# A change to a kernel

A Trainium2 kernel in Tile. Each change is traced through the code before it is run; then its result is given, and at the end why.

## The inputs

From the reference program:

~~~python
D_MODEL = 1024
BATCH = 1
SEQ = 1024
DEPTH = 1
CHUNK = 64
N_MEM = 256
MEM_HEADS = 4
MEM_HEAD_DIM = D_MODEL // MEM_HEADS
MIX_WIDTH = D_MODEL
HG_WIDTH = MIX_WIDTH // 2
HG_HEADS = 4
HG_HEAD_DIM = HG_WIDTH // HG_HEADS
SB_WIDTH = MIX_WIDTH - HG_WIDTH
SB_HEADS = 8
SB_HEAD_DIM = SB_WIDTH // SB_HEADS
SB_BLOCK = 128
D_FF = 2816
IN_COLS = 4 * HG_WIDTH + 3 * SB_WIDTH
EPS = 1e-6
kernel_name = "hybrid_hgrn2_stickbreaking_macaron_layer"
_drawn_inputs = setup_inputs
def setup_inputs(seed: int = 0) -> dict:
    key = jax.random.key(seed)
    ks = jax.random.split(key, 24)
    f32 = jnp.float32
    def w(k, shape, fan_in, gain=1.0):
        return (jax.random.normal(k, shape, f32) * (gain * fan_in ** -0.5)).astype(f32)
    def norm_gain(k, shape):
        return (1.0 + 0.02 * jax.random.normal(k, shape, f32)).astype(f32)
    return {
        "x": jax.random.normal(ks[0], (BATCH, SEQ, D_MODEL), f32),
        "mem": jax.random.normal(ks[1], (BATCH, N_MEM, D_MODEL), f32),
        "ffn1_norm": norm_gain(ks[2], (DEPTH, D_MODEL)),
        "ffn1_w_gu": w(ks[3], (DEPTH, D_MODEL, 2 * D_FF), D_MODEL),
        "ffn1_w_down": w(ks[4], (DEPTH, D_FF, D_MODEL), D_FF),
        "mix_norm": norm_gain(ks[5], (DEPTH, D_MODEL)),
        "w_in": w(ks[6], (DEPTH, D_MODEL, IN_COLS), D_MODEL),
        "hg_lb_raw": (0.5 * jax.random.normal(ks[7], (DEPTH + 1, HG_WIDTH), f32)).astype(f32),
        "hg_gnorm": norm_gain(ks[8], (DEPTH, HG_WIDTH)),
        "sb_gnorm": norm_gain(ks[9], (DEPTH, SB_WIDTH)),
        "w_out": w(ks[10], (DEPTH, MIX_WIDTH, D_MODEL), MIX_WIDTH),
        "mem_q_norm": norm_gain(ks[11], (DEPTH, D_MODEL)),
        "mem_kv_norm": norm_gain(ks[12], (DEPTH, D_MODEL)),
        "mem_w_q": w(ks[13], (DEPTH, D_MODEL, D_MODEL), D_MODEL),
        "mem_w_kv": w(ks[14], (DEPTH, D_MODEL, 2 * D_MODEL), D_MODEL),
        "mem_w_o": w(ks[15], (DEPTH, D_MODEL, D_MODEL), D_MODEL),
        "ffn2_norm": norm_gain(ks[16], (DEPTH, D_MODEL)),
        "ffn2_w_gu": w(ks[17], (DEPTH, D_MODEL, 2 * D_FF), D_MODEL),
        "ffn2_w_down": w(ks[18], (DEPTH, D_FF, D_MODEL), D_FF),
        "final_norm": norm_gain(ks[19], (D_MODEL,)),
    }
def setup_inputs(seed=0):
    import zlib
    import numpy as np
    out = dict(_drawn_inputs(seed))
    spreads = {}
    factors = {'ffn1_norm': 5.357,
     'mix_norm': 2.816,
     'hg_gnorm': 8.0,
     'sb_gnorm': 14.311,
     'mem_q_norm': 8.0,
     'mem_kv_norm': 8.0,
     'ffn2_norm': 8.0,
     'final_norm': 8.052}
    for name, (base, spread) in spreads.items():
        noise = np.random.default_rng([zlib.crc32(name.encode()), seed]).standard_normal(out[name].shape)
        drawn = base * np.exp(spread * noise) if base else spread * noise
        out[name] = __import__('jax').numpy.asarray(drawn.astype(out[name].dtype))
    for name, factor in factors.items():
        out[name] = (out[name] * factor).astype(out[name].dtype)
    return out
~~~

## The kernel

This version passes the check below. Parts that the changes do not touch are left out, as marked.

~~~python
from contextlib import ExitStack
import concourse.bass as bass
import concourse.tile as tile
from concourse import mybir
from concourse._compat import with_exitstack
F32 = mybir.dt.float32
F32R = mybir.dt.float32r
I32 = mybir.dt.int32
U32 = mybir.dt.uint32
AF = mybir.ActivationFunctionType
ALU = mybir.AluOpType
AX = mybir.AxisListType
PSUM = bass.MemoryType.PSUM
DRAM = bass.MemoryType.DRAM
P = 128
T = 1024
D = 1024
DC = D // P
H = 512
FF = 2816
FC = FF // P
# ... lines 22 to 25 left out
def hybrid_layer(ctx, tc, x, mem, ffn1_norm, ffn1_w_gu, ffn1_w_down, mix_norm, w_in, hg_lb_raw,
                 hg_gnorm, sb_gnorm, w_out, mem_q_norm, mem_kv_norm, mem_w_q, mem_w_kv, mem_w_o,
                 ffn2_norm, ffn2_w_gu, ffn2_w_down, final_norm, out):
    nc = tc.nc
    x, mem, out = x[0], mem[0], out[0]
    ffn1_w_gu, ffn1_w_down, ffn2_w_gu, ffn2_w_down = ffn1_w_gu[0], ffn1_w_down[0], ffn2_w_gu[0], ffn2_w_down[0]
    w_in, w_out, mem_w_q, mem_w_kv, mem_w_o = w_in[0], w_out[0], mem_w_q[0], mem_w_kv[0], mem_w_o[0]
    def pool(stack, name, bufs=1, space=None, side=None):
        kw = {} if space is None else {"space": space}
        if side:
            kw["side"] = side
        return stack.enter_context(tc.tile_pool(name=name, bufs=bufs, reuse_waits="tile", **kw))
    const = pool(ctx, "const")
    small = pool(ctx, "small")
    wraw = pool(ctx, "wraw", 2)
    xp = pool(ctx, "xp")
    hp = pool(ctx, "hp")
    dram = pool(ctx, "spill", 1, DRAM)
    ident = const.tile([P, P], F32, name="ident")
# ... lines 45 to 70 stand in the diff
    lb = const.tile([P, 4], F32, name="lb")
    oml = const.tile([P, 4], F32, name="oml")
    def load_gains(grow):
        for r0, v in ((GF1, ffn1_norm[0]), (GMIX, mix_norm[0]), (GMQ, mem_q_norm[0]), (GMKV, mem_kv_norm[0]),
# ... lines 75 to 81 stand in the diff
        lo = pl.tile(shape, F32R, name=tag + "l")
        nc.scalar.activation(hi, src, AF.Copy)
        nc.vector.tensor_tensor(lo, src, hi.bitcast(F32), op=ALU.subtract)
        return hi, lo
    def load_cols(pl, w, cols, width=P, k0=0, kn=DC):
        n = len(cols) * width
        raw = wraw.tile([P, kn, n], F32, name="wraw")
        wv = w.rearrange("(k p) c -> p k c", p=P)
        for i, c0 in enumerate(cols):
            nc.sync.dma_start(out=raw[:, :, i * width:(i + 1) * width], in_=wv[:, k0:k0 + kn, c0:c0 + width])
        return split(pl, "w", raw, [P, kn, n])
    def load_rows(pl, w, r0, tag="w"):
        raw = wraw.tile([P, D], F32, name="wraw")
        nc.sync.dma_start(out=raw, in_=w[r0:r0 + P, :])
        return split(pl, tag, raw, [P, D])
    def mm3(ps, lhs, rhs, start, stop):
        (lh, ll), (rh, rl) = lhs, rhs
        nc.tensor.matmul(ps, lh, rh, start=start, stop=False)
        nc.tensor.matmul(ps, lh, rl, start=False, stop=False)
        nc.tensor.matmul(ps, ll, rh, start=False, stop=stop)
    def proj_steps(ps, unit, h, order=range(DC)):
        wh, wl = unit
        for n, k in enumerate(order):
            mm3(ps, (wh[:, k, :], wl[:, k, :]), h[k], n == 0, n == DC - 1)
            yield
    def proj(ps, unit, h, order=range(DC)):
        for _ in proj_steps(ps, unit, h, order):
            pass
    def interleave(main, steps, fill, units):
        done = 0
        for i, _ in enumerate(main):
            while done < (i + 1) * units // steps:
                done += 1
# ... lines 115 to 123 stand in the diff
        nc.vector.tensor_scalar(b, ms.bitcast(I32), 1, None, op0=ALU.logical_shift_right)
        nc.vector.tensor_scalar(y.bitcast(I32), b, -1.0, RSQRT_SEED, op0=ALU.mult, op1=ALU.add)
        for _ in range(3):
            nc.vector.tensor_tensor(u, y, y, op=ALU.mult)
            nc.vector.scalar_tensor_tensor(u, u, -0.5, ms, op0=ALU.mult, op1=ALU.mult)
# ... lines 129 to 192 stand in the diff
                ps = columns(scaled, hf, c)
                g = G[:, GF1 + c:GF1 + c + 1]
                hi = hp.tile([P, H], F32R, name=f"hh{c}_{hf}")
# ... lines 196 to 202 stand in the diff
                xT[c, hf] = xp.tile([P, H], F32, name=f"x{c}_{hf}")
                if c % 2:
# ... lines 205 to 210 stand in the diff
        for r in range(2):
            nc.vector.tensor_tensor(e0[:, 4 * r:4 * r + 4], G[:, GLB + 4 * r:GLB + 4 * r + 4], mx, op=ALU.subtract)
        nc.scalar.activation(e0, e0, AF.Exp)
        nc.vector.tensor_tensor(mx, e0[:, 0:4], e0[:, 4:8], op=ALU.add)
# ... lines 215 to 221 stand in the diff
                wsl = (w[0][:, d * P:(d + 1) * P], w[1][:, d * P:(d + 1) * P])
# ... lines 223 to 276 stand in the diff
        ps = psp.tile([P, H], F32, name=tag)
        for t in range(4):
            nc.tensor.matmul(ps[:, n * t:n * (t + 1)], sq[:, t * P:(t + 1) * P], halves if pair else ones,
                             start=True, stop=True)
        y = rsqrt(ps[:, 0:4 * n], 4 * n, 1.0 / dim)
        yield
        yield
        bc = psp.tile([P, H], F32, name=tag)
        for t in range(4):
            for e in range(n):
                w = P // n
                nc.tensor.matmul(bc[e * w:(e + 1) * w, t * P:(t + 1) * P],
                                 y[:, n * t + e:n * t + e + 1].broadcast_to([P, w]), ident, start=True, stop=True)
        yield
        return bc
    def sb_proj(p, r):
        for n, c0 in (("q", 2048 + P * p), ("k", 2560 + P * p)):
# ... lines 294 to 307 stand in the diff
                    mm3(ps[:, q, :], lhs, (wh[:, k % 4, :], wl[:, k % 4, :]), k == 0, k == DC - 1)
# ... lines 309 to 331 stand in the diff
        halfway = {}
        later = []
        def z_steps(hf, e, g):
            rows = slice(64 * e, 64 * e + 64)
            for t in (2 * g, 2 * g + 1):
                width = (t + 1) * P
                carry = None
                qs = slice(t % 4 * P, t % 4 * P + P)
                qh, ql = r["q", t // 4]
                for s0 in ((0,) if width <= H else (H, 0)):
                    n = min(width - s0, H)
                    nn = max(n, 2 * P)
                    kh, kl = r["k", s0 // H]
                    z = psz.tile([P, H], F32, name="z")
                    mm3(z[:, 0:nn], (qh[rows, qs], ql[rows, qs]), (kh[rows, 0:nn], kl[rows, 0:nn]), True, True)
                    om = sbp.tile([P, H], F32, name="om", bufs=2)
                    b = b_tile()
                    nc.scalar.activation(om[:, 0:n], z[:, 0:n], AF.Sigmoid, scale=-0.125)
                    nc.scalar.activation(b[:, 0:n], z[:, 0:n], AF.Sigmoid, scale=0.125)
                    if carry is None:
                        dg = slice(n - P, n)
                        for a, fill in ((om, 1.0), (b, 0.0)):
                            nc.gpsimd.affine_select(out=a[:, dg], in_=a[:, dg], compare_op=ALU.is_gt, fill=fill,
                                                    base=0, pattern=[[-1, P]], channel_multiplier=1)
                    rev = om[:, n - 1::-1]
                    nc.vector.tensor_tensor_scan(rev, rev, rev, 1.0 if carry is None else carry,
                                                 op0=ALU.mult, op1=ALU.bypass)
                    nc.vector.tensor_tensor(b[:, 0:n - 1], b[:, 0:n - 1], om[:, 1:n], op=ALU.mult)
                    if carry is not None:
                        nc.vector.tensor_tensor(b[:, n - 1:n], b[:, n - 1:n], carry, op=ALU.mult)
# ... lines 362 to 364 left out
        def turn(hf, e, g, jj):
            diag = jj == g
            tr = pst.tile([P, H], F32, name="tr")
            offs = {2 * jj: 2 * P if diag else 0, 2 * jj + 1: 0 if diag else 2 * P}
            for j in (2 * jj, 2 * jj + 1):
                for t in (2 * g, 2 * g + 1):
# ... lines 371 to 373 left out
                    nc.tensor.transpose(tr[:, c0:c0 + P], w[hf, e, t, j // 4][:, j % 4 * P:j % 4 * P + P], ident)
            lo = P if diag else 0
            wh = sbp.tile([P, H], F32R, name="wh", bufs=2)
            wl = sbp.tile([P, H], F32R, name="wl", bufs=2)
# ... lines 378 to 380 left out
            nc.scalar.activation(wh[:, lo:H], tr[:, lo:H], AF.Copy)
            nc.vector.tensor_tensor(wl[:, lo:H], tr[:, lo:H], wh[:, lo:H].bitcast(F32), op=ALU.subtract)
            return wh, wl, offs
        def values(hf, e, g, jj, turned):
            wh, wl, offs = turned
            for j in (2 * jj, 2 * jj + 1):
                ws = slice(offs[j], offs[j] + 2 * P)
                vv = r["v", jj][:, j % 2, e * P:(e + 1) * P]
# ... lines 389 to 391 left out
        def finish_head(hf, e):
            o = halfway[hf, e]
            rows = slice(64 * e, 64 * e + 64)
            other = slice(64 - 64 * e, 128 - 64 * e)
            low = sbp.tile([P, H], F32R, name="wh", bufs=2)
            nc.scalar.activation(low[other, :], o[other, :], AF.Copy)
            yield
            nc.tensor.matmul(o, swap[other, :], low[other, :], start=False, stop=True, skip_group_check=True)
            if e == 0:
                halfway["sq", hf] = msc.tile([P, H], F32, name="sq")
                halfway["ob", hf] = msc.tile([P, H], F32, name="ob")
            sq, ob = halfway["sq", hf], halfway["ob", hf]
            nc.scalar.activation(sq[rows, :], o[rows, :], AF.Square)
            nc.scalar.activation(ob[rows, :], o[rows, :], AF.Copy, scale=G[rows, GSB + p:GSB + p + 1])
            yield
            if e == 1:
                bc = yield from head_rms(pst, "tr", sq, True, 64)
                mixed[4 + p, hf] = xp.tile([P, H], F32, name=f"x{4 + p}_{hf}")
                nc.vector.tensor_tensor(mixed[4 + p, hf], ob, bc, op=ALU.mult)
        yield from z_steps(*groups[0])
        for i, (hf, e, g) in enumerate(groups):
            if g % 2 == 0:
                halfway[hf, e] = None
            nxt = z_steps(*groups[i + 1]) if i + 1 < len(groups) else iter(())
            turned = {}
            for jj in range(g + 2):
                if jj <= g:
                    turned[jj] = turn(hf, e, g, jj)
# ... lines 420 to 422 left out
                    if next(nxt, 1) is None:
                        yield
                if jj >= 1:
                    if halfway[hf, e] is None:
                        for l in later:
                            for _ in l:
                                yield
                        later = []
                        halfway[hf, e] = pso.tile([P, H], F32, name="so")
                    values(hf, e, g, jj - 1, turned[jj - 1])
                    yield
            yield from nxt
            if g % 2:
                later.append(finish_head(hf, e))
        for l in later:
            yield from l
    SB_STEPS = 80
    def hg_proj(n, r):
# ... lines 441 to 464 stand in the diff
        sl = [slice(j * P, (j + 1) * P) for j in range(4)]
        A, tots = {}, {}
        def scores(hf):
            a = psz.tile([P, H], F32, name="z")
            k, q = r["hk", hf], r["hq", hf]
            for j in range(4):
                nc.tensor.matmul(a[:, sl[j]], k[:, sl[j]], q[:, sl[j]], start=True, stop=True)
            return a.rearrange("p (j t) -> p j t", j=4)
        for hf in range(2):
            A[hf] = hgp.tile([P, 4, P], F32, name="hA", bufs=2)
            a = scores(hf)
            q, f = r["hq", hf], r["hf", hf]
            nc.vector.tensor_tensor(A[hf], a, ident.unsqueeze(1).broadcast_to([P, 4, P]), op=ALU.mult)
            nc.vector.tensor_tensor(q, q, f, op=ALU.mult)
            tots[hf] = f
            yield
        for m in (1, 2, 4, 8, 16, 32, 64):
            for hf in range(2):
                a = scores(hf)
                nc.vector.copy_predicated(A[hf], masks[m].bitcast(U32).unsqueeze(1).broadcast_to([P, 4, P]), a)
                nb = H // (2 * m)
                tv = tots[hf].rearrange("p (b h) -> p b h", h=2)
                qv = r["hq", hf].rearrange("p (b h r) -> p b h r", h=2, r=m)[:, :, 1, :]
                kv = r["hk", hf].rearrange("p (b h r) -> p b h r", h=2, r=m)[:, :, 0, :]
                nc.vector.tensor_tensor(qv, qv, tv[:, :, 0:1].broadcast_to([P, nb, m]), op=ALU.mult)
                nc.vector.tensor_tensor(kv, kv, tv[:, :, 1:2].broadcast_to([P, nb, m]), op=ALU.mult)
                nt = r["hf", hf][:, 0:nb]
                nc.vector.tensor_tensor(nt, tv[:, :, 0], tv[:, :, 1], op=ALU.mult)
                tots[hf] = nt
                yield
        for hf in range(2):
            k = r["hk", hf]
            kt = psz.tile([P, H], F32, name="z")
            for j in range(4):
                nc.tensor.transpose(kt[:, sl[j]], k[:, sl[j]], ident)
            nc.scalar.activation(k, kt, AF.Copy)
# ... lines 501 to 503 left out
        for hf in range(2):
            o = pso.tile([P, H], F32, name="so")
            ds = psz.tile([P, H], F32, name="z")
            k, q = r["hk", hf], r["hq", hf]
            for j in range(4):
                iv = r["i", 2 * hf + j // 2][:, j % 2, :]
                nc.tensor.matmul(ds[:, sl[j]], k[:, sl[j]], iv, start=True, stop=True)
                nc.tensor.matmul(o[:, sl[j]], iv, A[hf][:, j, :], start=True, stop=state is None)
                if state is not None:
                    nc.tensor.matmul(o[:, sl[j]], state, q[:, sl[j]], start=False, stop=True)
                ns = hgp.tile([P, P], F32, name="S", bufs=2)
                if state is None:
                    nc.vector.tensor_copy(ns, ds[:, sl[j]])
                else:
                    nc.vector.scalar_tensor_tensor(ns, state, tots[hf][:, j:j + 1], ds[:, sl[j]], op0=ALU.mult, op1=ALU.add)
# ... lines 519 to 522 left out
            def post(hf, o):
                sq = msc.tile([P, H], F32, name="sq")
                nc.scalar.activation(sq, o, AF.Square)
                g = r["hg", hf]
                nc.vector.tensor_tensor(g, o, g, op=ALU.mult)
                yield
                bc = yield from head_rms(pst, "tr", sq, False, P)
                mixed[n, hf] = xp.tile([P, H], F32, name=f"x{n}_{hf}")
                nc.vector.tensor_tensor(mixed[n, hf], g, bc, op=ALU.mult)
            later.append(post(hf, o))
        for l in later:
            yield from l
    HG_STEPS = 30
    kT, vm = {}, {}
    def memory(kvp, wp, mp):
        ss = small.tile([P, 2], F32, name="ss2")
        tok = []
        mh = mp.tile([P, DC, NM], F32R, name="mh")
        ml = mp.tile([P, DC, NM], F32R, name="ml")
        for i in range(2):
            mt = mp.tile([P, D], F32, name="mt")
            nc.sync.dma_start(out=mt, in_=mem[i * P:(i + 1) * P, :])
            junk = wraw.tile([P, D], F32, name="wraw")
            nc.scalar.activation(junk, mt, AF.Square, accum_out=ss[:, i:i + 1])
            y = rsqrt(ss[:, i:i + 1], 1, 1.0 / D)
            nc.vector.tensor_scalar(mt, mt, y, None, op0=ALU.mult)
            for b in range(2):
                ps = psa.tile([P, H], F32, name="acc")
                for c in range(4):
                    nc.tensor.transpose(ps[:, c * P:(c + 1) * P], mt[:, (4 * b + c) * P:(4 * b + c + 1) * P], ident)
                for c in range(4):
                    g = G[:, GMKV + 4 * b + c:GMKV + 4 * b + c + 1]
                    dst = slice(i * P, (i + 1) * P)
                    src = ps[:, c * P:(c + 1) * P]
                    nc.scalar.activation(mh[:, 4 * b + c, dst], src, AF.Copy, scale=g)
                    nc.vector.scalar_tensor_tensor(ml[:, 4 * b + c, dst], src, g, mh[:, 4 * b + c, dst].bitcast(F32),
                                                   op0=ALU.mult, op1=ALU.subtract)
                yield
        mT = [(mh[:, c, :], ml[:, c, :]) for c in range(DC)]
        for c in range(0, DC, 2):
            ps = psa.tile([P, 2, NM], F32, name="acc")
            for i in range(2):
                unit = load_cols(wp, mem_w_kv, [(c + i) * P])
                yield from proj_steps(ps[:, i, :], unit, mT)
            kT[c // 2] = split(kvp, f"k{c // 2}", ps, [P, 2, NM])
        for c in range(4):
            units = [load_cols(wp, mem_w_kv, [D + c * NM], width=NM, k0=k0, kn=4) for k0 in (0, 4)]
            ps = psa.tile([P, 2, NM], F32, name="acc")
            for i in range(2):
                for k in range(DC):
                    wh, wl = units[k // 4]
                    mm3(ps[:, i, :], (mh[:, k, i * P:(i + 1) * P], ml[:, k, i * P:(i + 1) * P]),
                        (wh[:, k % 4, :], wl[:, k % 4, :]), k == 0, k == DC - 1)
# ... lines 576 to 578 left out
    mh_ = [[None] * DC, [None] * DC]
    def regroup(c, hf):
        hi = hp.tile([P, H], F32R, name=f"hh{c}_{hf}")
        lo = hp.tile([P, H], F32R, name=f"hl{c}_{hf}")
        nc.scalar.activation(hi, mixed[c, hf], AF.Copy)
        nc.vector.tensor_tensor(lo, mixed[c, hf], hi.bitcast(F32), op=ALU.subtract)
        mh_[hf][c] = (hi, lo)
        xT[c, hf] = xp.tile([P, H], F32, name=f"x{c}_{hf}")
        nc.sync.dma_start(out=xT[c, hf], in_=xs[c, hf])
    with ExitStack() as st:
        hgp = pool(st, "hgp", 1, side="right")
        msc = pool(st, "msc", 1, side="right")
        psa = pool(st, "psa", 3, PSUM)
        psz = pool(st, "psz", 2, PSUM)
# ... lines 593 to 600 stand in the diff
        for p in range(4):
            interleave(sb_attend(p, r), SB_STEPS, hg_proj(p, r), HG_PROJ_UNITS)
            if p < 3:
                nr = {}
                interleave(hg_attend(p, r), HG_STEPS, sb_proj(p + 1, nr), SB_PROJ_UNITS)
                r = nr
        sbs.close()
        kvs = ctx.enter_context(ExitStack())
        kvp = pool(kvs, "kvp", 1)
        kw = st.enter_context(ExitStack())
        kwp = pool(kw, "wkv", 2)
        mp = pool(kw, "mp", 1)
        def tail_fill():
            yield from memory(kvp, kwp, mp)
        for c in (4, 0, 5, 1, 6, 2, 7):
            for hf in range(2):
                regroup(c, hf)
# ... lines 618 to 631 stand in the diff
                for n, d in enumerate(ds_):
                    if hf == 0:
                        units.append(load_cols(wp, w_out, [d * P]))
# ... lines 635 to 642 stand in the diff
        pss = pool(st, "pss", 2, PSUM)
        psp = pool(st, "psp", 2, PSUM)
# ... lines 645 to 664 stand in the diff
            pr = {}
            def weights(t):
                sl = slice(t * P, (t + 1) * P)
                ps = pss.tile([P, NM], F32, name="s")
                for c in range(2):
                    qh, ql = q[n, hf][c]
                    mm3(ps, (qh[:, sl], ql[:, sl]), (kh[:, c, :], kl[:, c, :]), c == 0, c == 1)
                m = small.tile([P, 1], F32, name="cm", bufs=3)
                sm = small.tile([P, 1], F32, name="cs", bufs=3)
                pr[t] = cp.tile([P, NM], F32, name="p")
                nc.vector.reduce_max(m, ps, axis=AX.X)
                nc.vector.tensor_scalar(m, m, -0.0625, None, op0=ALU.mult)
                nc.scalar.activation(pr[t], ps, AF.Exp, bias=m, scale=0.0625, accum_out=sm)
                nc.vector.reciprocal(sm, sm)
                nc.vector.tensor_scalar(pr[t], pr[t], sm, None, op0=ALU.mult)
# ... lines 680 to 683 left out
            pt = [psp.tile([P, H], F32, name="pt") for _ in range(2)]
            for t in range(4):
                for c in range(2):
                    nc.tensor.transpose(pt[c][:, t * P:(t + 1) * P], pr[t][:, c * P:(c + 1) * P], ident)
# ... lines 688 to 691 left out
            pT = [split(fp, "f", pt[c], [P, H]) for c in range(2)]
            yield
            yield
            ov[n, hf] = []
            for v in range(2):
                ps = psq.tile([P, H], F32, name="q")
                vs = slice(v * P, (v + 1) * P)
                for c in range(2):
                    mm3(ps, (vh[:, c, vs], vl[:, c, vs]), pT[c], c == 0, c == 1)
                ov[n, hf].append(split(fp, "f", ps, [P, H]))
                yield
        def both(*gens):
            for g in gens:
                yield from g
        items = [(n, hf) for n in range(4) for hf in range(2)]
        for _ in q_proj(0, 0):
            pass
        for i, it in enumerate(items):
            fills = []
            if i + 1 < 8:
                fills.append(q_proj(*items[i + 1]))
            if i:
                fills.append(o_proj(*items[i - 1]))
# ... lines 715 to 729 stand in the diff
                for c in range(4):
                    nc.tensor.transpose(ps[:, c * P:(c + 1) * P], xT[4 * b + c, hf][:, t * P:(t + 1) * P], ident)
                ot = ap.tile([P, H], F32, name="a0h" if b else "a0l")
                if b:
                    nc.scalar.activation(ot, ps, AF.Copy, scale=y[:, t:t + 1])
                else:
# ... lines 736 to 743 stand in the diff
def kernel(**inputs):
    import numpy as np
    import concourse.bacc as bacc
    from concourse.bass_utils import run_bass_kernel_spmd
    nc = bacc.Bacc("TRN2", target_bir_lowering=False, num_devices=1)
    arrays, args = {}, []
    for name in _INS:
        a = np.ascontiguousarray(inputs[name])
        arrays[f"in_{name}_dram"] = a
        args.append(nc.dram_tensor(f"in_{name}_dram", a.shape, mybir.dt.from_np(a.dtype), kind="ExternalInput").ap())
    args.append(nc.dram_tensor("out_0_dram", (1, T, D), F32, kind="ExternalOutput").ap())
    with tile.TileContext(nc) as tc:
        hybrid_layer(tc, *args)
    r = run_bass_kernel_spmd(nc, [arrays], core_ids=[0])
    return r.results[0]["out_0_dram"]
~~~

## The check

Each version is built for the chip and then run in the instruction-level simulator with its race detector on. The run must end, and the outputs must be finite and agree with the reference within bounds. A version can fail by a data race, a semaphore race, a deadlock, NaN or inf, wrong values, a read of memory that it has not written, or a refusal by the build. The simulator fills memory that was never written with NaN and refuses most reads of bytes that still belong to an earlier tile. Tile gives a tile its slot at its first write; tiles of one tag take their slots in the order in which the code first writes them, while other ready work may be reordered; a deadlock over slots is found when the kernel is built.

## Change 1, to the kernel above

~~~diff
--- before.py
+++ after.py
@@ -45,26 +45,6 @@
     nc.gpsimd.memset(ident, 0.0)
     nc.gpsimd.affine_select(out=ident, in_=ident, compare_op=ALU.not_equal, fill=1.0, base=0,
                             pattern=[[-1, P]], channel_multiplier=1)
-    ones = const.tile([P, 1], F32, name="ones")
-    nc.gpsimd.memset(ones, 1.0)
-    halves = const.tile([P, 2], F32, name="halves")
-    nc.gpsimd.memset(halves, 0.0)
-    nc.gpsimd.memset(halves[0:64, 0:1], 1.0)
-    nc.gpsimd.memset(halves[64:128, 1:2], 1.0)
-    swap = const.tile([P, P], F32R, name="swap")
-    nc.scalar.activation(swap[:, 0:64], ident[:, 64:128], AF.Copy)
-    nc.scalar.activation(swap[:, 64:128], ident[:, 0:64], AF.Copy)
-    masks = {}
-    for m in (1, 2, 4, 8, 16, 32, 64):
-        mk = const.tile([P, P], F32, name=f"mask{m}")
-        nc.gpsimd.memset(mk, 0.0)
-        nc.gpsimd.memset(mk.rearrange("p (b h r) -> p b h r", h=2, r=m)[:, :, 1, :], 1.0)
-        nb = P // (2 * m)
-        nc.gpsimd.affine_select(out=mk, in_=mk, compare_op=ALU.is_ge, fill=0.0, base=0,
-                                pattern=[[-2 * m, nb], [0, 2 * m]], channel_multiplier=1)
-        nc.gpsimd.affine_select(out=mk, in_=mk, compare_op=ALU.is_ge, fill=0.0, base=m - 1,
-                                pattern=[[2 * m, nb], [0, 2 * m]], channel_multiplier=-1)
-        masks[m] = mk
     GF1, GMIX, GMQ, GMKV, GF2, GFIN, GHG, GSB, GLB = 0, 8, 16, 24, 32, 40, 48, 52, 56
     NG = 64
     G = const.tile([P, NG], F32, name="G")
@@ -75,7 +55,7 @@
                       (GF2, ffn2_norm[0]), (GFIN, final_norm), (GHG, hg_gnorm[0]), (GSB, sb_gnorm[0]), (GLB, hg_lb_raw[0]),
                       (GLB + 4, hg_lb_raw[1])):
             n = v.shape[0] // P
-            nc.sync.dma_start(out=grow[r0:r0 + n, :], in_=v.rearrange("(a p) -> a p", p=P))
+            nc.gpsimd.dma_start(out=grow[r0:r0 + n, :], in_=v.rearrange("(a p) -> a p", p=P))
     def split(pl, tag, src, shape=None, hi_src=None):
         shape = shape or [P, src.shape[-1]]
         hi = pl.tile(shape, F32R, name=tag + "h")
@@ -115,9 +95,9 @@
                 next(fill, None)
         for _ in fill:
             pass
-    def rsqrt(ss, n, scale):
+    def rsqrt(ss, n, scale, keep=""):
         ms = small.tile([P, n], F32, name=f"ms{n}")
-        y = small.tile([P, n], F32, name=f"y{n}", bufs=3)
+        y = small.tile([P, n], F32, name=f"y{n}{keep}", bufs=1 if keep else 3)
         u = small.tile([P, n], F32, name=f"u{n}")
         b = small.tile([P, n], I32, name=f"b{n}")
         nc.vector.tensor_scalar(ms, ss, scale, EPS, op0=ALU.mult, op1=ALU.add)
@@ -129,64 +109,67 @@
             nc.vector.scalar_tensor_tensor(y, u, 1.5, y, op0=ALU.add, op1=ALU.mult)
         return y
     xT = {}
-    def stats(hf, psn, tag, sqp):
-        acc = sqp.tile([P, H], F32, name="sqa")
-        nc.scalar.activation(acc, xT[0, hf], AF.Square)
-        for c in range(1, DC):
-            sq = sqp.tile([P, H], F32, name="sq", bufs=2)
-            nc.scalar.activation(sq, xT[c, hf], AF.Square)
-            nc.gpsimd.tensor_tensor(acc, acc, sq, op=ALU.add)
+    def arrive(c, hf, g0, sqp, acc, lift=True):
+        sq = sqp.tile([P, H], F32, name=f"sqa{hf}") if hf not in acc else sqp.tile([P, H], F32, name="sq", bufs=2)
+        nc.scalar.activation(sq, xT[c, hf], AF.Square)
+        if hf in acc:
+            nc.gpsimd.tensor_tensor(acc[hf], acc[hf], sq, op=ALU.add)
+        else:
+            acc[hf] = sq
+        if lift:
+            lift_chunk(c, hf, g0)
+    def lift_chunk(c, hf, g0):
+        g = G[:, g0 + c:g0 + c + 1]
+        hi = hp.tile([P, H], F32R, name=f"hh{c}_{hf}")
+        lo = hp.tile([P, H], F32R, name=f"hl{c}_{hf}")
+        nc.scalar.activation(hi, xT[c, hf], AF.Copy, scale=g)
+        nc.vector.scalar_tensor_tensor(lo, xT[c, hf], g, hi.bitcast(F32), op0=ALU.mult, op1=ALU.subtract)
+        hT[hf][c] = (hi, lo)
+    def inv_rms(hf, acc, psn, tag):
         ps = psn.tile([P, H], F32, name=tag)
         for t in range(4):
-            nc.tensor.matmul(ps[:, t:t + 1], acc[:, t * P:(t + 1) * P], ones, start=True, stop=True)
-        return rsqrt(ps[:, 0:4], 4, 1.0 / D)
-    def bcast(ps, y, n=4):
-        for t in range(n):
+            nc.tensor.matmul(ps[:, t:t + 1], acc[hf][:, t * P:(t + 1) * P], ones, start=True, stop=True)
+        return rsqrt(ps[:, 0:4], 4, 1.0 / D, f"h{hf}")
+    def spread(y, psn, tag, rp, name):
+        ps = psn.tile([P, H], F32, name=tag)
+        for t in range(4):
             nc.tensor.matmul(ps[:, t * P:(t + 1) * P], y[:, t:t + 1].broadcast_to([P, P]), ident,
                              start=True, stop=True)
-    def norm(hf, y, g0, psn, tag, sqp):
-        ps = psn.tile([P, H], F32, name=tag)
-        bcast(ps, y)
-        rs = sqp.tile([P, H], F32, name="rs")
+        rs = rp.tile([P, H], F32, name=name)
         nc.scalar.activation(rs, ps, AF.Copy)
-        h = []
-        for c in range(DC):
-            t = sqp.tile([P, H], F32, name="sq", bufs=2)
-            nc.vector.scalar_tensor_tensor(t, xT[c, hf], G[:, g0 + c:g0 + c + 1], rs, op0=ALU.mult, op1=ALU.mult)
-            hi = hp.tile([P, H], F32R, name=f"hh{c}_{hf}")
-            lo = hp.tile([P, H], F32R, name=f"hl{c}_{hf}")
-            nc.scalar.activation(hi, t, AF.Copy)
-            nc.vector.tensor_tensor(lo, t, hi.bitcast(F32), op=ALU.subtract)
-            h.append((hi, lo))
-        return h
+        return rs
+    hT = [[None] * DC, [None] * DC]
     f1 = ctx.enter_context(ExitStack())
-    f1_pools = pool(f1, "wf", 3), pool(f1, "wd", 3)
+    f1_pools = pool(f1, "wf", 3), pool(f1, "wd", 3), pool(f1, "psg", 4, PSUM)
     with ExitStack() as st:
         io = pool(st, "io", 1)
-        ps0 = pool(st, "ps0", 7, PSUM)
-        psn = pool(st, "psn0", 1, PSUM)
+        ps0 = pool(st, "ps0", 3, PSUM)
+        psn = pool(st, "psn0", 1, PSUM, "right")
         grow = io.tile([NG, P], F32, name="grow")
         tok = [io.tile([P, D], F32, name=f"xt{i}") for i in range(8)]
+        load_gains(grow)
         for i in range(8):
             (nc.sync if i % 2 == 0 else nc.scalar).dma_start(out=tok[i], in_=x[i * P:(i + 1) * P, :])
-            if i == 3:
-                load_gains(grow)
-        gp = psn.tile([P, H], F32, name="nm")
-        nc.tensor.transpose(gp[:, 0:NG], grow, ident[0:NG, 0:NG])
-        nc.vector.tensor_copy(G, gp[:, 0:NG])
         def columns(src, hf, c):
             ps = ps0.tile([P, H], F32, name="tp")
             for i in range(4):
                 nc.tensor.transpose(ps[:, i * P:(i + 1) * P], src[i][:, c * P:(c + 1) * P], ident)
             return ps
-        hcur = [[], []]
-        for hf in range(2):
-            ss = small.tile([P, 4], F32, name="ss4")
-            scaled = []
+        sums = []
+        for hf in range(2):
+            ss = small.tile([P, 4], F32, name="ss4", bufs=2)
             for i in range(4):
-                scaled.append(io.tile([P, D], F32, name="xsc", bufs=4))
-                nc.scalar.activation(scaled[i], tok[4 * hf + i], AF.Square, accum_out=ss[:, i:i + 1])
+                junk = io.tile([P, D], F32, name="xsc", bufs=4)
+                nc.scalar.activation(junk, tok[4 * hf + i], AF.Square, accum_out=ss[:, i:i + 1])
+            sums.append(ss)
+        for hf in range(2):
+            ss = sums[hf]
+            scaled = [io.tile([P, D], F32, name="xsc", bufs=4) for _ in range(4)]
             y = rsqrt(ss, 4, 1.0 / D)
+            if hf == 0:
+                gp = psn.tile([P, H], F32, name="nm")
+                nc.tensor.transpose(gp[:, 0:NG], grow, ident[0:NG, 0:NG])
+                nc.vector.tensor_copy(G, gp[:, 0:NG])
             for i in range(4):
                 nc.vector.tensor_scalar(scaled[i], tok[4 * hf + i], y[:, i:i + 1], None, op0=ALU.mult)
             for c in range(DC):
@@ -196,7 +179,7 @@
                 lo = hp.tile([P, H], F32R, name=f"hl{c}_{hf}")
                 nc.scalar.activation(hi, ps, AF.Copy, scale=g)
                 nc.vector.scalar_tensor_tensor(lo, ps, g, hi.bitcast(F32), op0=ALU.mult, op1=ALU.subtract)
-                hcur[hf].append((hi, lo))
+                hT[hf][c] = (hi, lo)
         for hf in range(2):
             for c in range(DC):
                 ps = columns(tok[4 * hf:4 * hf + 4], hf, c)
@@ -205,6 +188,26 @@
                     nc.vector.tensor_copy(xT[c, hf], ps)
                 else:
                     nc.scalar.activation(xT[c, hf], ps, AF.Copy)
+        ones = const.tile([P, 1], F32, name="ones")
+        nc.gpsimd.memset(ones, 1.0)
+        halves = const.tile([P, 2], F32, name="halves")
+        nc.gpsimd.memset(halves, 0.0)
+        nc.gpsimd.memset(halves[0:64, 0:1], 1.0)
+        nc.gpsimd.memset(halves[64:128, 1:2], 1.0)
+        swap = const.tile([P, P], F32R, name="swap")
+        nc.scalar.activation(swap[:, 0:64], ident[:, 64:128], AF.Copy)
+        nc.scalar.activation(swap[:, 64:128], ident[:, 0:64], AF.Copy)
+        masks = {}
+        for m in (1, 2, 4, 8, 16, 32, 64):
+            mk = const.tile([P, P], F32, name=f"mask{m}")
+            nc.gpsimd.memset(mk, 0.0)
+            nc.gpsimd.memset(mk.rearrange("p (b h r) -> p b h r", h=2, r=m)[:, :, 1, :], 1.0)
+            nb = P // (2 * m)
+            nc.gpsimd.affine_select(out=mk, in_=mk, compare_op=ALU.is_ge, fill=0.0, base=0,
+                                    pattern=[[-2 * m, nb], [0, 2 * m]], channel_multiplier=1)
+            nc.gpsimd.affine_select(out=mk, in_=mk, compare_op=ALU.is_ge, fill=0.0, base=m - 1,
+                                    pattern=[[2 * m, nb], [0, 2 * m]], channel_multiplier=-1)
+            masks[m] = mk
         mx = small.tile([P, 4], F32, name="lbm")
         e0 = small.tile([P, 8], F32, name="lbe")
         nc.vector.tensor_tensor(mx, G[:, GLB:GLB + 4], G[:, GLB + 4:GLB + 8], op=ALU.max)
@@ -215,7 +218,7 @@
         nc.vector.reciprocal(mx, mx)
         nc.vector.tensor_tensor(lb, e0[:, 0:4], mx, op=ALU.mult)
         nc.vector.tensor_scalar(oml, lb, -1.0, 1.0, op0=ALU.mult, op1=ALU.add)
-    def add_rows_steps(psd, group, rows, hf, scale):
+    def add_rows_steps(psd, group, rows, hf, scale, done=None):
         for d in range(DC):
             ps = psd.tile([P, H], F32, name="dn")
             for n, (a, w) in enumerate(zip(group, rows)):
@@ -223,54 +226,62 @@
                 mm3(ps, wsl, a, n == 0, n == len(group) - 1)
                 yield
             nc.vector.scalar_tensor_tensor(xT[d, hf], ps, scale, xT[d, hf], op0=ALU.mult, op1=ALU.add)
+            if done:
+                done(d, hf)
     def add_rows(*args):
         for _ in add_rows_steps(*args):
             pass
-    def swiglu(h, w_gu, w_down, pools, tail):
-        wp, dp = pools
+    def swiglu(rs, w_gu, w_down, pools, done, tail):
+        wp, dp, psg = pools
         with ExitStack() as st:
             ap = pool(st, "af", 4)
             sc = pool(st, "fsc", 2)
             sqp = pool(st, "fsq", 1)
-            psg = pool(st, "psg", 4, PSUM)
             psd = pool(st, "psd", 3, PSUM)
-            psn = pool(st, "psnf", 1, PSUM)
-            nxt = []
+            psn = pool(st, "psnf", 1, PSUM, "right")
+            acc = {}
             group = []
             for c in range(FC):
                 gate = load_cols(wp, w_gu, [c * P])
                 up = load_cols(wp, w_gu, [FF + c * P])
-                down = load_rows(wp, w_down, c * P) if c == FC - 1 else load_rows(dp, w_down, c * P, "d")
+                down = load_rows(dp, w_down, c * P, "d")
                 act = []
                 for hf in range(2):
                     ps = psg.tile([P, H], F32, name="gu")
-                    proj(ps, gate, h[hf])
+                    proj(ps, gate, hT[hf])
                     s = sc.tile([P, H], F32, name="s")
-                    nc.scalar.activation(s, ps, AF.Silu)
+                    if rs:
+                        nc.vector.tensor_tensor(s, ps, rs[hf], op=ALU.mult)
+                        nc.scalar.activation(s, s, AF.Silu)
+                        nc.gpsimd.tensor_tensor(s, s, rs[hf], op=ALU.mult)
+                    else:
+                        nc.scalar.activation(s, ps, AF.Silu)
                     act.append(s)
                 a = []
                 for hf in range(2):
                     ps = psg.tile([P, H], F32, name="gu")
-                    proj(ps, up, h[hf])
+                    proj(ps, up, hT[hf])
                     nc.vector.tensor_tensor(act[hf], act[hf], ps, op=ALU.mult)
                     a.append(split(ap, f"a{hf}", act[hf], [P, H]))
                 group.append((a, down))
-                if len(group) == (4 if c >= FC - 4 else 2):
+                if len(group) == 2:
+                    last = c == FC - 1
                     for hf in range(2):
-                        add_rows(psd, [g[0][hf] for g in group], [g[1] for g in group], hf, 0.5)
-                        if c == FC - 1:
-                            y = stats(hf, psn, "nm", sqp)
-                            nxt.append(tail(hf, y, psn, psg, ap, sqp))
+                        add_rows(psd, [g[0][hf] for g in group], [g[1] for g in group], hf, 0.5,
+                                 (lambda d, hf: done(d, hf, sqp, acc)) if last else None)
+                        if last:
+                            tail(hf, acc, psn, psg, ap)
                     group = []
-            return nxt
-    h = swiglu(hcur, ffn1_w_gu, ffn1_w_down, f1_pools,
-               lambda hf, y, psn, psg, ap, sqp: norm(hf, y, GMIX, psn, "nm", sqp))
-    f1.close()
-    xs = {}
-    for hf in range(2):
+    ys, rs = [None, None], [None, None]
+    def to_mixers(hf, acc, psn, psg, ap):
         for c in range(DC):
             xs[c, hf] = dram.tile([P, H], F32, name=f"xs{c}_{hf}")
             nc.sync.dma_start(out=xs[c, hf], in_=xT[c, hf])
+        ys[hf] = inv_rms(hf, acc, psn, "nm")
+        rs[hf] = spread(ys[hf], psn, "nm", xp, f"x3_{hf}")
+    xs = {}
+    swiglu(None, ffn1_w_gu, ffn1_w_down, f1_pools, lambda d, hf, sqp, acc: arrive(d, hf, GMIX, sqp, acc), to_mixers)
+    f1.close()
     mixed = {}
     def head_rms(psp, tag, sq, pair, dim):
         n = 2 if pair else 1
@@ -294,14 +305,15 @@
             unit = load_cols(mw, w_in, [c0])
             for hf in range(2):
                 ps = psa.tile([P, H], F32, name="acc")
-                yield from proj_steps(ps, unit, h[hf])
+                yield from proj_steps(ps, unit, hT[hf])
+                nc.vector.tensor_tensor(ps, ps, rs[hf], op=ALU.mult)
                 r[n, hf] = split(sbp, f"s{n}{hf}", ps, [P, H])
         units = [load_cols(mw, w_in, [3072 + P * p, 1024 + P * p], k0=k0, kn=4) for k0 in (0, 4)]
         for jj in range(4):
             ps = psa.tile([P, 2, 2 * P], F32, name="acc")
             for q in range(2):
                 t0 = (2 * jj + q) % 4 * P
-                hh = h[jj // 2]
+                hh = hT[jj // 2]
                 for k in range(DC):
                     wh, wl = units[k // 4]
                     lhs = (hh[k][0][:, t0:t0 + P], hh[k][1][:, t0:t0 + P])
@@ -309,23 +321,25 @@
                     if k % 2:
                         yield
             v = sbp.tile([P, 2, 2 * P], F32R, name=f"v{jj}")
-            vh = v.rearrange("p q (a b) -> p q a b", b=64)[:, :, 0::3, :]
-            vl = v.rearrange("p q (a b) -> p q a b", b=64)[:, :, 1:3, :]
-            src = ps[:, :, 0:P].rearrange("p q (e r) -> p q e r", e=2)
-            nc.scalar.activation(vh, src, AF.Copy)
-            nc.vector.tensor_tensor(vl, src, vh.bitcast(F32), op=ALU.subtract)
+            iv = hgp.tile([P, 2, P], F32, name=f"i{jj}")
+            for q in range(2):
+                y = ys[jj // 2][:, (2 * jj + q) % 4:(2 * jj + q) % 4 + 1]
+                vh = v[:, q, :].rearrange("p (a b) -> p a b", b=64)[:, 0::3, :]
+                vl = v[:, q, :].rearrange("p (a b) -> p a b", b=64)[:, 1:3, :]
+                src = ps[:, q, 0:P].rearrange("p (e r) -> p e r", e=2)
+                nc.scalar.activation(vh, src, AF.Copy, scale=y)
+                nc.vector.scalar_tensor_tensor(vl, src, y, vh.bitcast(F32), op0=ALU.mult, op1=ALU.subtract)
+                nc.scalar.activation(iv[:, q, :], ps[:, q, P:2 * P], AF.Copy, scale=y)
             r["v", jj] = v
-            iv = hgp.tile([P, 2, P], F32, name=f"i{jj}")
-            nc.scalar.activation(iv, ps[:, :, P:2 * P], AF.Copy)
             r["i", jj] = iv
     SB_PROJ_UNITS = 64
     nb_ = [0]
     def b_tile():
         nb_[0] += 1
-        n = nb_[0] % 8
+        n = nb_[0] % 6
         if n < 4:
             return sbp.tile([P, H], F32, name="b", bufs=4)
-        return xp.tile([P, H], F32, name=("x3_0", "x3_1", "x7_0", "x7_1")[n - 4])
+        return xp.tile([P, H], F32, name=("x7_0", "x7_1")[n - 4])
     def sb_attend(p, r):
         groups = [(hf, e, g) for hf in range(2) for e in range(2) for g in (2 * hf, 2 * hf + 1)]
         w = {}
@@ -441,24 +455,27 @@
         uq, uf, ug = [load_cols(mw, w_in, [c0 + P * n]) for c0 in (0, 512, 1536)]
         for hf in range(2):
             ps = psa.tile([P, H], F32, name="acc")
-            yield from proj_steps(ps, uq, h[hf])
+            yield from proj_steps(ps, uq, hT[hf])
             r["hq", hf] = hgp.tile([P, H], F32, name="hq", bufs=2)
-            nc.scalar.activation(r["hq", hf], ps, AF.Copy)
+            nc.vector.tensor_tensor(r["hq", hf], ps, rs[hf], op=ALU.mult)
         for hf in range(2):
             ps = psa.tile([P, H], F32, name="acc")
-            yield from proj_steps(ps, uf, h[hf])
+            yield from proj_steps(ps, uf, hT[hf])
             f = hgp.tile([P, H], F32, name="hf", bufs=2)
             k = hgp.tile([P, H], F32, name="hk", bufs=2)
-            nc.scalar.activation(f, ps, AF.Sigmoid)
+            nc.vector.tensor_tensor(f, ps, rs[hf], op=ALU.mult)
+            nc.scalar.activation(f, f, AF.Sigmoid)
             nc.vector.tensor_scalar(f, f, oml[:, n:n + 1], lb[:, n:n + 1], op0=ALU.mult, op1=ALU.add)
             nc.vector.tensor_scalar(k, f, -1.0, 1.0, op0=ALU.mult, op1=ALU.add)
             r["hf", hf], r["hk", hf] = f, k
         for hf in range(2):
             ps = psa.tile([P, H], F32, name="acc")
-            yield from proj_steps(ps, ug, h[hf])
+            yield from proj_steps(ps, ug, hT[hf])
             gs = hgp.tile([P, H], F32, name="hg", bufs=2)
-            nc.scalar.activation(gs, ps, AF.Sigmoid)
-            nc.vector.scalar_tensor_tensor(gs, gs, G[:, GHG + n:GHG + n + 1], ps, op0=ALU.mult, op1=ALU.mult)
+            sg = hgp.tile([P, H], F32, name="hA", bufs=2)
+            nc.vector.tensor_tensor(gs, ps, rs[hf], op=ALU.mult)
+            nc.scalar.activation(sg, gs, AF.Sigmoid)
+            nc.vector.scalar_tensor_tensor(gs, sg, G[:, GHG + n:GHG + n + 1], gs, op0=ALU.mult, op1=ALU.mult)
             r["hg", hf] = gs
     HG_PROJ_UNITS = 48
     def hg_attend(n, r):
@@ -593,8 +610,8 @@
         pst = pool(st, "pst", 2, PSUM)
         pso = pool(st, "pso", 1, PSUM)
         sbs = st.enter_context(ExitStack())
+        mw = pool(sbs, "mw", 3)
         sbp = pool(sbs, "sbp", 1)
-        mw = pool(sbs, "mw", 3)
         r = {}
         for _ in sb_proj(0, r):
             pass
@@ -618,14 +635,15 @@
         interleave(hg_attend(3, r), HG_STEPS, tail_fill(), KV_UNITS)
         kw.close()
     order = (4, 0, 5, 1, 6, 2, 7, 3)
+    crp = pool(ctx, "crp", 1, side="right")
     with ExitStack() as st:
         wp = pool(st, "wo", 3)
         sqp = pool(st, "osq", 1)
         psa = pool(st, "psw", 4, PSUM)
-        psn = pool(st, "psnw", 1, PSUM)
+        psn = pool(st, "psnw", 1, PSUM, "right")
         for hf in range(2):
             regroup(3, hf)
-        h = []
+        acc = {}
         for ds_ in ((0, 1), (2, 3, 4), (5, 6, 7)):
             units = []
             for hf in range(2):
@@ -635,8 +653,11 @@
                     ps = psa.tile([P, H], F32, name="wo")
                     proj(ps, units[n], mh_[hf], order)
                     nc.vector.tensor_tensor(xT[d, hf], xT[d, hf], ps, op=ALU.add)
+                    arrive(d, hf, GMQ, sqp, acc, False)
                 if ds_[-1] == DC - 1:
-                    h.append(norm(hf, stats(hf, psn, "nm", sqp), GMQ, psn, "nm", sqp))
+                    for c in range(DC):
+                        lift_chunk(c, hf, GMQ)
+                    rs[hf] = spread(inv_rms(hf, acc, psn, "nm"), psn, "nm", crp, f"rs{hf}")
     with ExitStack() as st:
         wp = pool(st, "wq", 4)
         psq = pool(st, "psq", 2, PSUM)
@@ -645,20 +666,30 @@
         psd = pool(st, "psdc", 2, PSUM)
         cs = st.enter_context(ExitStack())
         cp = pool(cs, "cp", 2)
-        fp = pool(cs, "fp", 8)
+        fp = pool(cs, "fp", 7)
         uq, rows, q, ov = {}, {}, {}, {}
+        acc = {}
+        class scratch:
+            @staticmethod
+            def tile(shape, dtype, name, bufs=None):
+                return fp.tile(shape, dtype, name="fl" if name == "sq" else "fh")
+        def last_done(d, hf):
+            arrive(d, hf, GF2, scratch, acc)
+            if d == DC - 1:
+                rs[hf] = spread(inv_rms(hf, acc, psp, "pt"), psp, "pt", crp, f"rs{hf}")
         def q_proj(n, hf):
             if hf == 0:
                 uq[n] = [load_cols(wp, mem_w_q, [(2 * n + c) * P]) for c in range(2)]
             q[n, hf] = []
             for c in range(2):
                 ps = psq.tile([P, H], F32, name="q")
-                yield from proj_steps(ps, uq[n][c], h[hf])
+                yield from proj_steps(ps, uq[n][c], hT[hf])
+                nc.vector.tensor_tensor(ps, ps, rs[hf], op=ALU.mult)
                 q[n, hf].append(split(fp, "f", ps, [P, H]))
         def o_proj(n, hf):
             if hf == 0:
                 rows[n] = [load_rows(wp, mem_w_o, (2 * n + v) * P) for v in range(2)]
-            yield from add_rows_steps(psd, ov[n, hf], rows[n], hf, 1.0)
+            yield from add_rows_steps(psd, ov[n, hf], rows[n], hf, 1.0, last_done if n == 3 else None)
         def attend(n, hf):
             kh, kl = kT[n]
             vh, vl = vm[n]
@@ -715,15 +746,12 @@
             interleave(attend(*it), 12, both(*fills), 16 * len(fills))
         for _ in o_proj(*items[7]):
             pass
-        cs.close()
-        sqp = pool(st, "csq", 1)
-        h = []
-        for hf in range(2):
-            h.append(norm(hf, stats(hf, psp, "pt", sqp), GF2, psp, "pt", sqp))
     kvs.close()
-    def finish(hf, y, psn, psg, ap, sqp):
-        for c in range(DC):
-            nc.scalar.activation(xT[c, hf], xT[c, hf], AF.Copy, scale=G[:, GFIN + c:GFIN + c + 1])
+    def arrive_last(d, hf, sqp, acc):
+        arrive(d, hf, None, sqp, acc, False)
+        nc.scalar.activation(xT[d, hf], xT[d, hf], AF.Copy, scale=G[:, GFIN + d:GFIN + d + 1])
+    def finish(hf, acc, psn, psg, ap):
+        y = inv_rms(hf, acc, psn, "nm")
         for t in range(4):
             for b in range(2):
                 ps = psg.tile([P, H], F32, name="gu")
@@ -736,8 +764,8 @@
                     nc.vector.tensor_scalar(ot, ps, y[:, t:t + 1], None, op0=ALU.mult)
                 nc.sync.dma_start(out=out[hf * H + t * P:hf * H + (t + 1) * P, b * H:(b + 1) * H], in_=ot)
     with ExitStack() as f2:
-        f2_pools = pool(f2, "wf2", 3), pool(f2, "wd2", 3)
-        swiglu(h, ffn2_w_gu, ffn2_w_down, f2_pools, finish)
+        f2_pools = pool(f2, "wf2", 3), pool(f2, "wd2", 3), pool(f2, "psg2", 4, PSUM)
+        swiglu(rs, ffn2_w_gu, ffn2_w_down, f2_pools, arrive_last, finish)
 _INS = ["x", "mem", "ffn1_norm", "ffn1_w_gu", "ffn1_w_down", "mix_norm", "w_in", "hg_lb_raw", "hg_gnorm",
         "sb_gnorm", "w_out", "mem_q_norm", "mem_kv_norm", "mem_w_q", "mem_w_kv", "mem_w_o", "ffn2_norm",
         "ffn2_w_gu", "ffn2_w_down", "final_norm"]
~~~

### Trace

1. Inventory in diff order.
- `ones`, `halves`, `swap`, `masks` move below the transposes; gain loads move to the gpsimd queue and come first.
- `rsqrt` gets `keep`, giving tags `y4h0`, `y4h1` with one buffer.
- `stats`/`norm` become `arrive`, `lift_chunk`, `inv_rms`, `spread`; `hT` as `lift_chunk` fills it holds raw x times gain, and its rms factor comes after the matmul.
- PSUM: `psg` moves outward, `ps0` 7 to 3, `psn` pools go right. `ss4` gets 2 buffers.
- `swiglu` takes `rs` and `done`, always groups 2, rows always from `dp`.
- `rs` takes xp tags `x3_0`, `x3_1`; `b_tile` runs modulo 6.
- q, k, v, i, hq, hf, hg are scaled; `sg` uses tag `hA`. `mw` opens before `sbp`.
- `crp` (right) holds later `rs`; `fp` 8 to 7; `scratch` borrows `fh`, `fl`; `last_done`, `arrive_last`, `finish` change.

2. Are moved constants written before their readers? `ones` is first read in `inv_rms` at the end of FFN1, `halves` and `swap` in the mixers, `masks` in `hg_attend`. All follow the memsets. `ident` stays first. `grow` gets 6*8+4*4 = 64 rows, all of `NG`, before the transpose; `G` is copied before the first `columns` drain with `g`.

3. `xsc`: 8 junk tiles, then 8 scaled, over 4 slots. Junk has no later reader; the scaled tiles of half 0 free after eight `columns`. `ss4` keeps both halves live with 2 buffers. No cycle.

4. PSUM banks. Input stage: 4+3+1 = 8. `swiglu`: 4+3+1 = 8. Output projection: 4+1. Attention is unchanged at 2+2+2+2. Mixers open after `f1.close()`.

5. Does `lift_chunk` overwrite operands still needed? In FFN1 `done` runs only for c = 21, after both halves' gate and up projections. In the output projection, lifts for a half follow its d = 7 projection, so `mh_` is spent. In attention, `last_done` runs for n = 3: `o_proj(3,0)` fills item 7, `q_proj(3,1)` filled item 6. The lazy `h[k]` read therefore sees GMQ chunks. Closed.

6. Arithmetic. Matmul of y broadcast with `ident` gives out[m,n] = y[n], the token factor in each column. Gate: silu(g·rs)·rs·up_raw equals silu(g)·up. For v and i, tokens sit on partitions; `(2 * jj + q) % 4` picks y's column: jj=0 gives 0,1; jj=1 gives 2,3; jj=3 gives 2,3 of half 1. Slices `0::3` and `1:3` of a = 4 give two 64-blocks each, as `src` does. `gs = sg*G*gs` is x·sigmoid·gain. `arrive_last` squares before scaling by GFIN, and Tile orders the in-place write after the square.

7. Operand legality. `tensor_tensor(ps, ps, rs[hf])` has one PSUM input and writes fp32; the PSUM page allows both. The gpsimd multiply takes `s` and `rs`, both SBUF. A ScalarE scale may be a [P,1] operand.

8. Does `rs` in `x3_hf` destroy something? `to_mixers` stores xT[3,hf] to DRAM first, and `arrive` has read it. `b_tile` no longer names x3. The next tile under the tag is `mixed[3, hf]` in `hg_attend(3)`; the last `rs` readers, `sb_proj(3)` and `hg_proj(3)`, come earlier. `ys` tags are next written by `inv_rms` in the output projection. Closed.

9. Six b slots instead of eight: deadlock? Tiles per group are 2,2,2,2,4,4,4,4 (24 per p). A group's tiles wait for tiles of earlier groups, freed by `turn` of those groups. `turn` takes tr, wh and wl, none held by a later `z_steps`; a stalled z holds only `psz` and `om`. The chain runs backwards only.

10. Does x7_0 close a cycle at p = 3? `mixed[7,0]` is written during the fifth group, and tile 16 (16 % 6 = 4) then wants x7_0. It waits for `regroup(7,0)`'s reads of mixed[7,0], which write hh7_0 and hl7_0. Those wait for hT readers ending in `hg_proj(3)`, which uses psa, mw and hgp and needs nothing of `sb_attend(3)`. `sg` needs an `hA` slot, freed by `hg_attend(2)`. So these reads are able to run ahead as ready work. x7_1 sees tile 23 before `mixed[7,1]`. No cycle.

11. `fp` with 7. Late in a middle item, fh holds ov(i-1) 2, pT 2, q(i+1) 2 and ov(i)[0] 1 = 7. The next tile waits for pT, whose last matmuls go into PSUM before that write, or for ov(i-1), freed by an independent `o_proj`. Item 7: ov(3,0) 2, pT 2, ov(3,1) 2, acc[0] 1 = 7. In fl the same with one `sq`, freed after its add. `pt` slots drain independently too. `scratch` keeps shape and element size.

12. SBUF bytes per partition, limit about 208 KiB. const 4992; small about 992 with 32-byte padding; wraw 8192; xp 32768; hp 65536: 112480.
- FFN2: 24576+24576+32768+4096+8192+4096 = 98304, total 210784.
- Mixers: mw 24576, sbp 45056, hgp 25600, msc 4096, total 211808.
- Attention: kvp 32768, crp 4096, wq 32768, cp 2048, fp 28672, total 212832, right about at the limit.

Against the old kernel, attention trades fp's 4096 for crp's 4096 and adds 96 bytes in `small`. The unprinted lines could hold small tiles; the sum on the printed lines fits.

13. `crp` opens on the right after `hgp` and `msc` close, and stays until the end; `kvs` closes on the left. The second `spread` into `rs0` waits for `q_proj(3,0)`; `rs1` waits for `q_proj(3,1)`.

14. Forecast: no race, stale read or cycle follows from the lines. The riskiest new access is `rs` living in `x3_hf` through the mixers, closed by the DRAM store before it and by `b_tile` losing those names. What remains is the thin attention-stage space margin.

Verdict before the run: it passes the check (chance of passing: 77 in 100).

### Result

The version passed the check.

## Why change 1 passed

A near version deadlocked:

~~~text
DeadlockException: Deadlock detected!
Tile sqa_11902 (needed by I-11903, InstActivation from kernel.py::114) is waiting for a slot of tag 'sqa' (without tag= or offset=, a tile's tag is its name) of pool 'osq' (bufs=1); all of that tag's slots are held by sqa_11839.
Tile sq_12093 (needed by I-12094, InstActivation from kernel.py::114) is waiting for a slot of tag 'sq' (without tag= or offset=, a tile's tag is its name) of pool 'osq' (bufs=2); all of that tag's slots are held by sq_11930, sq_12064.
[cut]
~~~

From that version to this one:

~~~diff
--- before.py
+++ after.py
@@ -111,5 +111,5 @@
     xT = {}
     def arrive(c, hf, g0, sqp, acc, lift=True):
-        sq = sqp.tile([P, H], F32, name="sqa") if hf not in acc else sqp.tile([P, H], F32, name="sq", bufs=2)
+        sq = sqp.tile([P, H], F32, name=f"sqa{hf}") if hf not in acc else sqp.tile([P, H], F32, name="sq", bufs=2)
         nc.scalar.activation(sq, xT[c, hf], AF.Square)
         if hf in acc:
@@ -673,5 +673,5 @@
             @staticmethod
             def tile(shape, dtype, name, bufs=None):
-                return fp.tile(shape, dtype, name="fh" if name == "sqa" else "fl")
+                return fp.tile(shape, dtype, name="fl" if name == "sq" else "fh")
         def last_done(d, hf):
             arrive(d, hf, GF2, scratch, acc)
~~~

The riskiest place is the output projection. It runs both halves inside each chunk group, `for ds_ in ((0, 1), (2, 3, 4), (5, 6, 7))`, and calls `arrive(d, hf, GMQ, sqp, acc, False)` after each row. So `acc[1]` is first written while `acc[0]` still has chunks 2 to 7 to add, and both sums are live until `inv_rms`. `name=f"sqa{hf}"` gives each sum its own slot in the one-buffer pool `osq`.

With the single name `sqa`, the near version's message shows the jam. `sqa_11902`, likely `acc[1]`, waits for the slot of `sqa_11839`, likely `acc[0]`. The two `sq` slots are held by `sq_11930` and `sq_12064`, likely half 1's chunks 1 and 2, which cannot be added until `acc[1]` exists. `sq_12093`, likely half 1's chunk 3, waits, and half 0's chunks 5 to 7 come behind it in the tag's order. So `acc[0]` never finishes.

The rule comes from the message and the check's text: a slot is freed only after its tile's last use, and tiles of one tag are first written in code order.

The second hunk keeps `scratch` in step: both `sqa0` and `sqa1` still map to `fh`. In `swiglu` each half's sum ends in `tail` before the next starts, and in attention chain (3,0) ends before (3,1), so those places do not interleave.

On a chip. No chip run of this version is shown, and a pass in the simulator leaves that open.

The trace in hindsight. The recounts hold: 64 gain rows, 24 b tiles per p, 211808 bytes in the mixers, 212832 in attention, right about at the limit.

The gap is one of coverage. Step 1 lists the new tags but not `sqa{hf}`, and no step walks the output projection's group-by-half order, where the near version deadlocked. Step 11 counts `acc[0]` only in `fp`. Steps 8 to 10 closed real risks with code lines.

Step 10 leans on `z_steps` yields, some of whose lines are left out. The pass settles its doubt about x7_0 and step 12's doubt about space in the build.

To carry over. When a sum is moved into the loop that produces its terms, list how many such sums are live at once in each caller's loop order, and compare that with the slots of the tag, including the scratch tag that feeds them.
